# A change to a kernel

A Trainium2 kernel in Tile. Each change is traced through the code before it is run; then its result is given, and at the end why.

## The inputs

From the reference program:

~~~python
D_MODEL = 1024
BATCH = 1
SEQ = 512
DEPTH = 2
GRID_W = 64
CTX_LEN = 256
HEAD_DIM = 64
NORM_EPS = 1e-6
POOL_WIDTH = D_MODEL // 4
POOL_WINDOWS = (2, 4, 8, 16)
POOL_GROUP = POOL_WIDTH // 4
GLA_WIDTH = D_MODEL // 4
GLA_DK = 64
GLA_DV = 64
GLA_HEADS = GLA_WIDTH // GLA_DV
GLA_GATE_RANK = 16
GLA_GATE_NORM = 16.0
GLA_CHUNK = 64
ATTN_WIDTH = D_MODEL // 2
ATTN_Q_HEADS = ATTN_WIDTH // HEAD_DIM
ATTN_KV_HEADS = ATTN_Q_HEADS // 4
ATTN_KV_WIDTH = ATTN_KV_HEADS * HEAD_DIM
Q_BLOCK = 128
ROPE_THETA = 10000.0
MLP_HIDDEN = 4 * D_MODEL
IN_SIZES = (POOL_WIDTH,
            GLA_HEADS * GLA_DK, GLA_HEADS * GLA_DK,
            GLA_WIDTH, GLA_WIDTH,
            GLA_GATE_RANK, GLA_GATE_RANK,
            ATTN_WIDTH, ATTN_KV_WIDTH, ATTN_KV_WIDTH)
IN_WIDTH = sum(IN_SIZES)
MIX_WIDTH = POOL_WIDTH + GLA_WIDTH + ATTN_WIDTH
DEPTH_2 = 1
SSM_EXPAND = 2
SSM_D_INNER = SSM_EXPAND * D_MODEL
SSM_HEAD_DIM = 64
SSM_N_HEADS = SSM_D_INNER // SSM_HEAD_DIM
CONV_K = 4
def setup_inputs(seed=0):
    out = dict(first_inputs(seed))
    for name, value in second_inputs(seed + 1).items():
        if name != "x":
            out[name + "_2"] = value
    return out
def setup_inputs(seed=0):
    import zlib
    import numpy as np
    out = dict(_drawn_inputs(seed))
    spreads = {}
    factors = {'b_gate': 3.379,
     'g_gla': 3.49,
     'g_q': 8.0,
     'g_k': 8.0,
     'norm_mix_post_2': 2.725,
     'ssm_D_2': 7.011}
    for name, (base, spread) in spreads.items():
        noise = np.random.default_rng([zlib.crc32(name.encode()), seed]).standard_normal(out[name].shape)
        drawn = base * np.exp(spread * noise) if base else spread * noise
        out[name] = __import__('jax').numpy.asarray(drawn.astype(out[name].dtype))
    for name, factor in factors.items():
        out[name] = (out[name] * factor).astype(out[name].dtype)
    return out
~~~

## The kernel

This version passes the check below. Parts that the changes do not touch are left out, as marked.

~~~python
import numpy as np
from contextlib import ExitStack, nullcontext
import concourse.bass as bass
import concourse.tile as tile
from concourse import mybir
LAG = 1
F32 = mybir.dt.float32
F32R = mybir.dt.float32r
I8 = mybir.dt.int8
I32 = mybir.dt.int32
AF = mybir.ActivationFunctionType
ALU = mybir.AluOpType
# ... lines 13 to 15 left out
NL = 512
NC = 256
# ... lines 18 to 20 left out
    v = np.asarray(v, np.float32).reshape(-1, 128)
    return v.T
def _pack(w, cols, kb=4):
    K, N = w.shape
# ... lines 25 to 30 stand in the diff
    def add(self, name, arr):
        arr = np.asarray(arr, np.float32)
        assert arr.shape[0] == 128
        arr = arr.reshape(128, -1)
        self.at[name] = (self.n, self.n + arr.shape[1])
        self.parts.append(arr)
        self.n += arr.shape[1]
    def array(self):
        return np.ascontiguousarray(np.concatenate(self.parts, axis=1))
def _bands():
# ... lines 41 to 43 left out
    for gi, w in enumerate((2, 4, 8, 16)):
# ... lines 45 to 60 left out
def _rope():
# ... lines 62 to 64 left out
    for half, pos in enumerate((t // 64, t % 64)):
# ... lines 66 to 73 left out
def prepare(i):
    a = {}
    V = Vecs()
    a["xT"] = np.ascontiguousarray(i["x"][0].T.reshape(8, 128, NL).transpose(1, 0, 2)).reshape(128, -1)
    a["cT"] = np.ascontiguousarray(i["ctx"][0].T.reshape(8, 128, NC).transpose(1, 0, 2)).reshape(128, -1)
    V.add("c", _fm(i["c"][0]))
    V.add("cc", _fm(i["c_ctx"]))
    V.add("c2", _fm(i["c_2"][0]))
    for l in range(2):
        V.add(f"b_mod{l}", _fm(i["b_mod"][l]))
        V.add(f"g_mix{l}", _fm(i["g_mix"][l]))
        V.add(f"g_mlp{l}", _fm(i["g_mlp"][l]))
        V.add(f"s_pool{l}", _fm(i["s_pool"][l]))
        bg = np.asarray(i["b_gate"][l]).reshape(2, 4, 64)
        V.add(f"bg{l}", bg.transpose(0, 2, 1).reshape(128, 4))
        w = np.asarray(i["w_in"][l])
        p, gq, gk, gv, gg, rf, rb, aq, ak, av = np.split(
            w, np.cumsum([256, 256, 256, 256, 256, 16, 16, 512, 128, 128])[:-1], axis=1)
        a[f"w_in{l}"] = _pack(np.concatenate([gv, gk, gq, ak, av, aq, gg, p], axis=1), 256)
# ... lines 93 to 108 left out
    V.add("b_ada", _fm(i["b_ada_2"][0]))
    for n in ("norm_mix_pre", "norm_mix_post", "norm_mlp_pre", "norm_mlp_post"):
        V.add(n, _fm(i[n + "_2"][0]))
    w = np.asarray(i["w_in_2"][0])
    zs, xbc, dt, qkv, zg, b, aa, gs, gd = np.split(
        w, np.cumsum([2048, 4096, 32, 4096, 2048, 16, 16, 1024, 1024])[:-1], axis=1)
    xbc = xbc.reshape(1024, 16, 256)[:, XBC_ORDER].reshape(1024, -1)
    a["w_in2"] = _pack(np.concatenate([qkv, xbc, zg, zs, gd, gs], axis=1), 256)
# ... lines 117 to 121 left out
    V.add("conv", np.stack([_fm(c) for c in conv], axis=-1))
    V.add("conv_b", _fm(i["ssm_conv_b_2"][0]))
# ... lines 124 to 127 left out
    V.add("g_final", _fm(i["g_final"]))
    V.add("ident", np.eye(128, dtype=np.float32))
    j = np.arange(128)
    V.add("triu", (j[:, None] <= j[None]).astype(np.float32))
    V.add("striu", (j[:, None] < j[None]).astype(np.float32))
    half = (j[:, None] // 64) == (j[None] // 64)
    V.add("btriu", (half & (j[:, None] <= j[None])).astype(np.float32))
    first = j[None] < 64
    V.add("tail", np.where(first, -1.0 * (half & (j[:, None] > j[None])), 1.0 * (half & (j[:, None] <= j[None]))))
    V.add("ones", np.ones((128, 128)))
    V.add("power", np.full((128, 1), -0.5))
    comb = np.zeros((128, 2), np.float32)
    comb[::32, 0] = comb[1::32, 1] = 1
    V.add("comb", comb)
    a["vecs"] = V.array()
    lm = np.zeros((128, 7, 128), np.float32)
    for l in range(7):
        s = 1 << l
        lm[:, l] = ((j[:, None] // (2 * s)) == (j[None] // (2 * s))) & ((j[:, None] // s) != (j[None] // s))
    a["lmask"] = lm.reshape(128, -1)
    a["bands"] = _bands()
# ... lines 149 to 155 stand in the diff
    NORM2 = ("gk", "gm", "gG", "dd")
    NORMC = ("cs", "cv", "cr", "ct")
    URGENT = 0
    def __init__(self, ctx, tc, A, at):
        self.ctx, self.tc, self.nc, self.A, self.at = ctx, tc, tc.nc, A, at
        self.n = 0
        self.flip = self.flop = 0
        self.later, self.rate = [], 1
        self.sb = ctx.enter_context(tc.tile_pool(name="sb", bufs=1))
        self.own = self.sb
        self.pp = ctx.enter_context(tc.tile_pool(name="pp", bufs=1, space=PSUM))
        self.dr = ctx.enter_context(tc.tile_pool(name="dr", bufs=1, space=bass.MemoryType.DRAM))
    def t(self, shape, tag, bufs=1, dt=F32):
        self.n += 1
        pool = self.sb if tag in self.SHARED else self.own
        return pool.tile(list(shape), dt, tag=tag, name=f"{tag}_{self.n}", bufs=bufs)
# ... lines 172 to 177 left out
    def ps(self, tag="mm", bufs=2, w=512):
# ... lines 179 to 185 left out
    def vec(self, name):
        lo, hi = self.at[name]
        return self.vecs[:, lo:hi]
    def copy(self, out, in_, eng=None):
        nc = self.nc
        if eng is None:
            self.flip ^= 1
            eng = "a" if self.flip else "v"
        if eng == "a":
            nc.scalar.activation(out, in_, AF.Copy)
        elif eng == "v":
            nc.vector.tensor_copy(out, in_)
        else:
            nc.gpsimd.tensor_copy(out, in_)
    def split(self, src, hi, lo, f=None):
        nc = self.nc
        nc.scalar.activation(hi, src, AF.Copy)
        nc.vector.tensor_tensor(lo, src, hi.bitcast(F32), op=ALU.subtract)
# ... lines 204 to 232 left out
    def dense(self, name, groups, h, n, consume, halves=(0, 1), soon=True):
        for g in groups:
            ps = [self.ps()[:, :n] for _ in range(2)]
            for q in halves:
                hi, lo = self.whalf(name, 2 * g + q, 1024, 4)
                for mb in range(2):
                    c = slice(mb * 128, (mb + 1) * 128)
                    for k in range(4):
                        a = h[(q - halves[0]) * 4 + k]
                        self.mm3(ps[mb], hi[:, k, c], lo[:, k, c], a[0], a[1],
                                 q == halves[0] and k == 0, q == halves[-1] and k == 3)
                    if q == halves[-1]:
                        with self.urgent() if soon else nullcontext():
                            consume(g, mb, ps[mb])
            self.tick(self.rate)
# ... lines 248 to 261 left out
        tag, bufs = self.SIDE
        return self.ps(tag, bufs)[:, :n]
    def squares(self, x, n, tags, gains=(None,)):
# ... lines 265 to 267 left out
        for k in range(8):
            for gain, acc in zip(gains, accs):
                sq = self.w(tags[0], n) if k > 1 else acc[k]
# ... lines 271 to 273 left out
        ps = self.bank(len(gains) * nb)
        out = []
        for i, acc in enumerate(accs):
# ... lines 277 to 290 left out
        ps = self.bank(nb * 128)
# ... lines 292 to 306 left out
    def conditions(self, a, b):
# ... lines 308 to 310 left out
        for j, v in enumerate((a, b)):
# ... lines 312 to 316 left out
    def modulation(self, name, st, bias, part, bank="mm"):
        nc = self.nc
        mod = self.t([128, 8, 2], "mod", 20)
        def piece(gg):
            g = part * 4 + gg
            ps = self.ps(bank, 2 if bank == "mm" else 1)
            n = 4 if bank == "mm" else 2
            for q in range(8 // n):
                raw = self.t([128, 1024], "wraw", 3) if n == 4 else self.t([128, 512], "mraw", 2)
# ... lines 326 to 331 left out
            self.copy(rows, ps[:, :256], "v")
# ... lines 333 to 335 left out
            nc.vector.tensor_tensor(mod[:, 2 * gg:2 * gg + 2], ps[:, 256:260].rearrange("p (a b) -> p a b", b=2),
                                    bias[:, 2 * g:2 * g + 2].unsqueeze(2).to_broadcast([128, 2, 2]), op=ALU.add)
        self.later += [lambda gg=gg: piece(gg) for gg in range(4)]
        return mod
    def tick(self, n=1):
        while n and self.later:
            self.later.pop(0)()
            n -= 1
    def gain(self, mod, j, g):
        t = self.t([128, 8], "gs", 8)
        self.nc.vector.scalar_tensor_tensor(t, mod[:, :, j], 1.0, self.vec(g), op0=ALU.add, op1=ALU.mult)
        return t
    def consts(self):
        nc, A = self.nc, self.A
        n = A["vecs"].shape[1]
        const = self.t([128, n + 224], "const")
        self.vecs = const[:, :n]
# ... lines 353 to 355 left out
        lf = const[:, n:].bitcast(I8)
# ... lines 357 to 359 left out
            nc.sync.dma_start(m, A["lmask"][:, a:b])
            nc.vector.tensor_copy(lf[:, a:b], m)
    def area(self, tag, w=8192):
# ... lines 363 to 375 stand in the diff
                self.copy(out[b + j], ps[:, j * 256:(j + 1) * 256])
        return f
    def dup(self, out, scale):
        nc = self.nc
        def f(b, ps):
            for j in range(2):
                x = self.w("E")
                src = ps[:, j * 256:(j + 1) * 256].rearrange("p (h d) -> p h d", h=4)
                nc.scalar.activation(x.rearrange("p (h a d) -> p h a d", h=4, a=2),
                                     src.unsqueeze(2).to_broadcast([128, 4, 2, 64]), AF.Copy, scale=scale)
# ... lines 386 to 389 left out
                self.copy(out[b + j], tp)
        return f
    def gla_proj(self, l, h, n, o):
        nc = self.nc
        w = self.t([128, 1024], "wraw", 3)[:, :256]
        nc.sync.dma_start(w, self.A[f"w_r{l}"][0])
        ps = self.ps()[:, :n]
# ... lines 397 to 402 left out
        self.copy(o["r"], ps, "a")
        w, ntb = f"w_in{l}", n // 128
        self.tokens(w, 0, h, ntb, self.keep(o["gv"]))
        self.tokens(w, 1, h, ntb, self.dup(o["kd"], 1.0))
        if "qd" in o:
            self.tokens(w, 2, h, ntb, self.dup(o["qd"], 0.125))
    def att_proj(self, l, h, n, o):
        w, ntb = f"w_in{l}", n // 128
        self.tokens(w, 3, h, ntb, self.keep(o["kv"]))
        if "aq0" in o:
            self.tokens(w, 4, h, ntb, self.keep(o["aq0"]))
            self.tokens(w, 5, h, ntb, self.keep(o["aq1"]))
    def rest_proj(self, l, h, n, o):
        w, ntb = f"w_in{l}", n // 128
        self.tokens(w, 6, h, ntb, self.keep(o["gg"]))
        self.tokens(w, 7, h, ntb, self.keep(o["p"]))
    def gla_states(self, l, o, n, init):
# ... lines 420 to 423 left out
        space = self.t([128, 8, 256], "gst")
        bg = self.vec(f"bg{l}")
        o["tot"] = []
        for c in range(nch):
# ... lines 428 to 431 left out
            y, a, B = self.w("K"), self.w("Q"), o["B"][c]
            nc.vector.tensor_tensor(h4(y), h4(zp), bg.unsqueeze(2).to_broadcast([128, 4, 128]), op=ALU.add)
# ... lines 434 to 455 left out
            up = self.sm()
# ... lines 457 to 463 left out
        S = [space[:, c] for c in range(nch)]
# ... lines 465 to 478 left out
    def gla_out(self, l, o, n):
# ... lines 480 to 484 left out
        for c in range(nch):
            B, kd, qd, tot = o["B"][c], o["kd"][c], o["qd"][c], o["tot"][c]
            AT = self.w("AT")
            X = None
            for lv in (6, 5, 4, 3, 2, 1, 0):
                s = 1 << lv
                v = lambda a: a.rearrange("p (g t) -> p g t", t=2 * s)
                E, K, Q = self.w("E"), self.w("K"), self.w("Q")
                up, dn = slice(s, 2 * s), slice(0, s)
# ... lines 494 to 531 left out
                nc.tensor.matmul(op[:, e], h4(QE)[:, hh], o["S"][c][:, e], start=False, stop=True)
# ... lines 533 to 535 left out
            sq = self.w("E", 256)
# ... lines 537 to 539 left out
        rs, tt = self.t([128, 16], "grs", 2), self.t([128, 16], "gtt", 2)
# ... lines 541 to 547 left out
    def gla_gate(self, o, n, out):
# ... lines 549 to 551 left out
        for c in range(nch):
            x, gg = o["gv"][c], o["gg"][c]
            th = self.w("K", 256)
            nc.scalar.activation(th, gg, AF.Tanh, scale=0.5)
            nc.vector.scalar_tensor_tensor(th, th, 1.0, gg, op0=ALU.add, op1=ALU.mult)
            nc.vector.tensor_tensor(e4(th), e4(th), self.ggla.unsqueeze(1).to_broadcast([128, 4, 64]), op=ALU.mult)
            nc.vector.tensor_tensor(x, x, th, op=ALU.mult)
        for j in range(2):
# ... lines 560 to 562 left out
            self.copy(out[j], tp[:, :n])
    def small(self, l):
# ... lines 565 to 570 left out
        nc.sync.dma_start(gr[:, :192], self.A[f"g_rows{l}"].to_broadcast([128, 192]))
# ... lines 572 to 575 left out
        for i, g in enumerate((self.gq, self.gk)):
# ... lines 577 to 580 left out
            for tb in range(4):
                nc.vector.tensor_tensor(r[:, tb, 0], r[:, tb, 0], g, op=ALU.mult)
                for x in range(2):
                    nc.vector.tensor_tensor(sw(r[:, tb, 1])[:, :, x], sw(r[:, tb, 1])[:, :, x], sw(g)[:, :, 1 - x],
# ... lines 585 to 589 left out
    def turn(self, dst, x, nh, g, table, tb):
        nc = self.nc
        xv = x.rearrange("p (h d) -> p h d", h=nh)
        two = lambda a: a.unsqueeze(2).to_broadcast([128, nh, 2, 64])
        if table is None:
            nc.vector.tensor_tensor(dst, two(xv), g.unsqueeze(1).unsqueeze(1).to_broadcast([128, nh, 2, 64]), op=ALU.mult)
# ... lines 596 to 599 left out
        nc.vector.tensor_tensor(hv(a), xv, table[:, tb, 0].unsqueeze(1).to_broadcast([128, nh, 64]), op=ALU.mult)
        r5 = lambda t: t.rearrange("p (h r x i) -> p h r x i", r=2, x=2, i=16)
        sin = table[:, tb, 1].rearrange("p (r x i) -> p r x i", x=2, i=16)
        for xx in range(2):
            nc.vector.tensor_tensor(r5(b)[:, :, :, xx], r5(x)[:, :, :, 1 - xx],
                                    sin[:, :, xx].unsqueeze(1).to_broadcast([128, nh, 2, 16]), op=ALU.mult)
        nc.gpsimd.tensor_tensor(dst, two(hv(a)), two(hv(b)), op=ALU.add)
    def keys(self, l, o, n, table):
# ... lines 608 to 625 stand in the diff
                tp = self.ps("at", 1).rearrange("p (g t) -> p g t", g=2)
            k = o["kv"][tb][:, :128]
            kt = self.w("d", 256)
            self.turn(kt.rearrange("p (h a d) -> p h a d", h=2, a=2), k, 2, self.gk, table, tb)
            for g in range(2):
                nc.tensor.transpose(tp[:, g, tb % 2 * 128:tb % 2 * 128 + 128], kt[:, g * 128:(g + 1) * 128], self.ident)
            if tb % 2:
                t = slice((tb - 1) * 128, (tb + 1) * 128)
# ... lines 634 to 637 left out
        return [(K[:, g], K[g * 64:g * 64 + 64, 2]) for g in range(2)], [x[:, 128:] for x in o["kv"]]
    def keep_values(self, v):
        out = self.take(self.t([128, 256], "vc", 2), 0, 2, 128)
# ... lines 641 to 643 left out
    def attend(self, l, o, n, ksets, table, out):
        nc = self.nc
        ntb = n // 128
        nk = sum(c for _, _, c in ksets)
        sc = self.t([128, 32], "qsc", 2)
        tt = self.t([128, 32], "qtt", 2)
        sv = self.t([128, 32], "qsv", 2)
# ... lines 651 to 657 stand in the diff
        nc.vector.tensor_scalar(sv[:, :m], sv[:, :m], 1.0 / 64, EPS, op0=ALU.mult, op1=ALU.add)
        self.rsqrt(sv[:, :m], sc[:, :m], tt[:, :m])
        nc.vector.tensor_scalar(sc[:, :m], sc[:, :m], 0.125, None, op0=ALU.mult)
        sl = [self.ps("SL", 2) for _ in range(2)]
        sx = self.ps("SC", 1) if len(ksets) == 2 else None
        place = [[sl[side][:, :c] if i == 0 else sx[:, side * 256:side * 256 + 256] for i, (_, _, c) in enumerate(ksets)]
# ... lines 664 to 666 left out
        def queries(g, qb):
# ... lines 668 to 670 left out
            c = (g * ntb + qb) * 4
            nc.gpsimd.tensor_tensor(a4, a4, sc[:, c:c + 4].unsqueeze(2).to_broadcast([128, 4, 64]), op=ALU.mult)
            d = self.w("d")
            self.turn(d.rearrange("p (h a d) -> p h a d", h=4, a=2), aq, 4, self.gq, table, qb)
            tp = self.ps("at", 1)
# ... lines 676 to 682 left out
        def scores(g, qb, hh, q, x, at):
            his, qh = halves(g)[0], q[:, hh * 128:(hh + 1) * 128]
            for i, (kk, _, c) in reversed(list(enumerate(ksets))):
                hi, lo = kk[g]
                nc.tensor.matmul(at[i], qh, hi, start=True, stop=False)
                nc.tensor.matmul(at[i], qh[his], lo, start=False, stop=True)
                nc.vector.tensor_reduce(x[:, i, hh:hh + 1], at[i], axis=AX.X, op=ALU.max, negate=True)
            if len(ksets) == 2:
                nc.vector.tensor_tensor(x[:, 0, hh:hh + 1], x[:, 0, hh:hh + 1], x[:, 1, hh:hh + 1], op=ALU.min)
            return at
        def weights(hh, x, S, op):
# ... lines 694 to 696 left out
            for i in range(len(ksets) - 1, -1, -1):
                c = ksets[i][2]
                e = p[:, done:done + c]
                nc.scalar.activation(e, S[i], AF.Exp, bias=x[:, 0, hh:hh + 1], accum_out=x[:, 2 + i, hh:hh + 1])
                tp = self.ps("at", 1) if c == NL else op[:, 256:]
                for b in range(0, c, 128):
                    nc.tensor.transpose(tp[:, b:b + 128], e[:, b:b + 128], self.ident)
                self.copy(pt[:, done:done + c], tp, "a" if c == NL or hh % 2 else "v")
                done += c
            return pt
        def values(g, qb, hh, x, pt, op, os):
            for b, v in enumerate(vals):
# ... lines 709 to 719 left out
                tp = self.ps("at", 1)
# ... lines 721 to 727 left out
        blocks = [(g, qb) for g in range(2) for qb in range(ntb)]
        ready = {0: queries(*blocks[0])}
        stats, opt, ost, S, pts = {}, {}, {}, {}, {}
        total = len(blocks) * 4
        def first(n):
# ... lines 733 to 737 left out
            S[n] = scores(*blocks[b], hh, ready[b], stats[b], place[n % 2])
            if hh == 0 and b + 1 < len(blocks):
                ready[b + 1] = queries(*blocks[b + 1])
        first(0)
        for n in range(total + LAG):
            first(n + 1)
            if n < total:
# ... lines 745 to 749 left out
                pts[n] = weights(hh, stats[b], S[n], opt[b])
            if n >= LAG:
                b, hh = divmod(n - LAG, 4)
                values(*blocks[b], hh, stats[b], pts[n - LAG], opt[b], ost[b])
    def pool(self, l, o, n, out):
        nc = self.nc
        ntb = n // 128
        sums = [self.ps()[:, :n] for _ in range(2)]
        for pr in range(2):
            ps = sums[pr]
            for half in range(2):
# ... lines 761 to 767 left out
                for tb in range(ntb):
                    v = 0 if tb == 0 else 2 if tb == ntb - 1 else 1
                    t0 = tb * 128
                    more = (tb > 0) + (tb < ntb - 1)
                    nc.tensor.matmul(ps[r, t0:t0 + 128], o["p"][tb][:, ch], bt[:, v * 128:(v + 1) * 128],
                                     start=True, stop=False, skip_group_check=True)
                    if tb > 0:
                        more -= 1
                        nc.tensor.matmul(ps[r, t0:t0 + 8], o["p"][tb - 1][:, ch], bt[:, 384:392],
                                         start=False, stop=(more == 0), skip_group_check=True)
                    if tb < ntb - 1:
                        nc.tensor.matmul(ps[r, t0 + 120:t0 + 128], o["p"][tb + 1][:, ch], bt[:, 392:400],
                                         start=False, stop=True, skip_group_check=True)
        for pr in range(2):
            self.copy(out[pr], sums[pr])
        for pr in range(2):
# ... lines 784 to 805 stand in the diff
    def put(self, x):
        self.nx += 1
        self.xd = self.dr.tile([128, 8 * NL], F32, tag="xd", name=f"xd_{self.nx}", bufs=2)
        for k in range(8):
            self.nc.sync.dma_start(self.xd[:, k * NL:(k + 1) * NL], x[k])
    def residual(self, x, gate):
        nc = self.nc
        def f(mb, ps, first=True, last=True):
            nc.vector.scalar_tensor_tensor(x[mb], ps, gate[:, mb:mb + 1], x[mb], op0=ALU.mult, op1=ALU.add)
        return f
    def block1(self):
# ... lines 817 to 819 left out
        H = self.area("h2", 2048)
        cx = self.take(H, 0, 8, NC)
# ... lines 822 to 830 left out
        def finish(l, j, n, x, hm, hid, tags):
            r = self.residual(x, M[l][2][:, :, j])
            self.dense(f"w_out{l}", range(4), hm, n, lambda g, mb, ps: r(g * 2 + mb, ps))
            side = self.SIDE
            if j:
                self.SIDE = "mm", 2
            self.norm_mod(x, n, self.gain(M[l][4], j, f"g_mlp{l}"), M[l][3][:, :, j], hm, tags)
            self.SIDE = side
            self.mlp(f"w_up{l}", f"w_down{l}", hm, n, hid, tags[3], self.residual(x, M[l][5][:, :, j]))
# ... lines 840 to 850 stand in the diff
        fin = self.gla_states(0, o, NC, None)
        kc, vc = self.keys(0, o, NC, None)
        vc = self.keep_values(vc)
        self.gla_out(0, o, NC)
        mp, mg, ma = self.take(U, 3584, 2, NC), self.take(U, 512, 2, NC), self.take(U, 6144, 4, NC)
        self.attend(0, o, NC, [(kc, vc, NC)], None, ma)
        self.pool(0, o, NC, mp)
        self.gla_gate(o, NC, mg)
# ... lines 859 to 861 left out
        mcd = self.dram([128, 8 * NC], "mcd")
        nc.sync.dma_start(mcd[:, :512], U[:, 3584:4096])
        nc.sync.dma_start(mcd[:, 512:1024], U[:, 512:1024])
# ... lines 865 to 883 stand in the diff
            mp, mg = self.take(U, 7168, 2, NL), self.take(U, 1024, 2, NL)
            self.pool(l, o, NL, mp)
            self.gla_gate(o, NL, mg)
            mix = mp + mg + ma
            if l == 0:
                hc, H = self.pairs(self.area("h0", 4096), 0, 8, NC), self.area("h2", 2048)
                cx = self.take(H, 0, 8, NC)
                nc.sync.dma_start(H, A["cT"])
                for k in range(8):
                    m = self.w("ct", NC)
                    nc.sync.dma_start(m, mcd[:, k * NC:(k + 1) * NC])
# ... lines 895 to 907 stand in the diff
                kc, vc = self.keys(1, o, NC, None)
                vc = self.keep_values(vc)
            else:
                st = self.conditions(self.vec("c2"), self.vec("c2"))
                self.m2 = [self.modulation("w_ada", st, self.vec("b_ada"), i) for i in range(6)]
                self.tick(24)
# ... lines 914 to 921 stand in the diff
                self.x = x
                self.last = self.squares(x, NL, ("E", "K", "Q"), (None, self.vec("g_final")))
    def first_norms(self, x, gs, sh, hs):
# ... lines 925 to 934 left out
        gg = self.t([128, 8], "gg2")
        nc.vector.tensor_tensor(gg, gs, g, op=ALU.mult)
        self.modulate(x, NL, self.spread(r2), gg, sh, hs, tags)
# ... lines 938 to 949 left out
    def gate_pairs(self):
        self.flop ^= 1
        return self.bigpairs() if self.flop else self.hpairs()
    def bigpairs(self):
        out = []
        for _ in range(4):
            out += self.pairs(self.t([128, 16, 128], "big", 4).rearrange("p a b -> p (a b)"), 0, 2, NL)
        return out
    def dram(self, shape, name, bufs=1):
        self.n += 1
        return self.dr.tile(list(shape), F32, tag=name, name=f"{name}_{self.n}", bufs=bufs)
    def conv_silu(self, ps, blk, bias):
        nc = self.nc
        w = lambda j: self.hconv[:, blk * 4 + j:blk * 4 + j + 1]
        raw, acc, u = self.w("fr"), self.w("fa"), self.w("fu")
        with self.urgent():
            nc.scalar.activation(raw, ps, AF.Copy)
        if bias is None:
            nc.scalar.activation(acc, raw, AF.Copy, scale=w(3))
        else:
            nc.scalar.activation(acc, raw, AF.Identity, scale=w(3), bias=bias)
        nc.scalar.activation(u[:, 3:], raw[:, :NL - 3], AF.Copy, scale=w(0))
        for j in (2, 1):
            d = 3 - j
            nc.vector.scalar_tensor_tensor(acc[:, d:], raw[:, :NL - d], w(j), acc[:, d:], op0=ALU.mult, op1=ALU.add)
        nc.gpsimd.tensor_tensor(acc[:, 3:], acc[:, 3:], u[:, 3:], op=ALU.add)
        nc.scalar.activation(u, acc, AF.Tanh)
        nc.vector.scalar_tensor_tensor(acc, u, 1.0, acc, op0=ALU.add, op1=ALU.mult)
        return acc
# ... lines 979 to 1004 left out
        ps = self.ps()[:64, :]
# ... lines 1006 to 1031 left out
        nc.vector.tensor_tensor(la, sp, negA.unsqueeze(1).to_broadcast([128, 4, 48]), op=ALU.mult)
# ... lines 1033 to 1059 left out
    def gdn_inputs(self, h, groups):
        nc = self.nc
        def f(g, mb, ps):
# ... lines 1063 to 1066 left out
            if blk < 8:
                sq = self.w("dn")
# ... lines 1069 to 1075 left out
            if blk < 16:
                sq = self.w("dn")
# ... lines 1078 to 1085 left out
    def gdn_scales(self):
# ... lines 1087 to 1091 left out
        rs, tt = self.t([128, 64], "l2r"), self.t([128, 64], "l2t")
# ... lines 1093 to 1100 left out
        h2 = lambda a: a.rearrange("p c (e r) -> p c e r", r=2)
        mk = lambda nm: self.t([128, 4, 16], nm)
        self.brk2, self.brk, self.eG, self.wrk = mk("brk2"), mk("brk"), mk("eG"), mk("wrk")
        nc.vector.tensor_tensor(h2(self.brk), h2(self.beta), two(self.rk), op=ALU.mult)
        nc.vector.tensor_tensor(h2(self.brk2), h2(self.brk), two(self.rk), op=ALU.mult)
# ... lines 1106 to 1112 left out
        for hg in range(4):
# ... lines 1114 to 1170 left out
    def gdn_join(self, c, st, rd, half):
# ... lines 1172 to 1174 left out
        for hg in range(4):
# ... lines 1176 to 1194 left out
        y, rb, tb = self.ps("gp", 3), self.ps("gp", 3), self.ps("gp", 3)
# ... lines 1196 to 1200 left out
        self.copy(Y[0:32], y[0:32], "v")
        self.copy(Y[64:96], y[64:96], "a")
        for h in range(16):
            nc.tensor.matmul(rb[0:32, col(h, 32)], T[0:32, h, 0:32], Y[0:32, col(h, 32)], start=True, stop=True)
            nc.tensor.matmul(rb[64:96, col(h, 32)], T[64:96, h, 0:32], Y[64:96, col(h, 32)], start=True, stop=True)
            nc.tensor.matmul(tb[32:64, col(h, 32)], Y[0:32, col(h, 32)], T[0:32, h, 0:32], start=True, stop=True)
# ... lines 1207 to 1209 left out
        nc.vector.tensor_scalar(T[32:64, :, 0:32], w3(tb[32:64], 32), -1.0, None, op0=ALU.mult)
        for e in range(2):
# ... lines 1212 to 1216 left out
            self.copy(Y2[0:64], y2[0:64])
# ... lines 1218 to 1221 left out
    def gdn_chunk(self, c, st, S):
# ... lines 1223 to 1225 left out
        for hg in range(4):
            v, kt, at = self.w("dv"), self.w("dk", 256), self.w("da")
            nc.sync.dma_start(v, self.vt[c][:, hg * 512:(hg + 1) * 512])
            nc.sync.dma_start(kt, self.kt[c][:, hg * 256:(hg + 1) * 256])
            nc.sync.dma_start(at, self.atd[c][:, hg * 512:(hg + 1) * 512])
            H = [hg * 4 + j for j in range(4)]
            p4 = lambda a: a.rearrange("p (h e) -> p h e", h=4)
            v4 = v.rearrange("p (j r e) -> p j (r e)", j=2, r=2)
            nc.gpsimd.tensor_tensor(v4, v4, self.irk[:, c, hg * 2:hg * 2 + 2].unsqueeze(2).to_broadcast([128, 2, 256]),
                                    op=ALU.mult)
            if c > 0:
                kq = self.w("gk").rearrange("p (j a t) -> p j a t", j=2, a=2)
                nc.sync.dma_start(kq, self.qkf[:, c, hg * 2:hg * 2 + 2])
                qe = self.w("dq")
                self.broadcast_rows(qe, self.rowG, c * 16 + hg * 4, 4)
                nc.scalar.activation(qe, qe, AF.Exp)
                for j in range(2):
                    q3 = p4(qe)[:, 2 * j:2 * j + 2]
                    nc.gpsimd.tensor_tensor(q3, q3, kq[:, j, 1].unsqueeze(1).to_broadcast([128, 2, 128]), op=ALU.mult)
# ... lines 1245 to 1251 stand in the diff
            vp = gp()
            for j, hh in enumerate(H):
                nc.tensor.matmul(p4(vp)[:, j], d["NT"][:, hh], p4(v)[:, j], start=True, stop=True)
            vn, vd = self.w("dn"), self.w("dd")
            bc = lambda a: a[:, c, hg * 4:hg * 4 + 4].unsqueeze(2).to_broadcast([128, 4, 128])
            if c < 3:
                nc.vector.tensor_tensor(p4(vd), p4(vp), bc(self.wrk), op=ALU.mult)
                up = gp()
                for j in range(2):
                    nc.tensor.matmul(up[:, j * 256:(j + 1) * 256], kt[:, j * 128:(j + 1) * 128],
                                     vd[:, j * 256:(j + 1) * 256], start=True, stop=True)
            nc.vector.tensor_tensor(p4(vn), p4(vp), bc(self.brk2), op=ALU.mult)
            op = gp()
# ... lines 1265 to 1278 stand in the diff
            self.copy(vn, op, "a")
            nc.scalar.activation(vd, vn, AF.Square)
            nc.vector.tensor_reduce(self.sso[:, c, hg * 4:hg * 4 + 4], p4(vd), axis=AX.X, op=ALU.add)
            nc.scalar.dma_start(self.od[c][:, hg * 512:(hg + 1) * 512], vn)
    def gdn(self, h, space):
        nc = self.nc
        self.qkf = self.dram([128, 4, 8, 2, 128], "qkf")
        self.vt, self.kt = self.dram([4, 128, 2048], "vt"), self.dram([4, 128, 1024], "kt")
# ... lines 1287 to 1293 stand in the diff
        for c in range(4):
            if c % 2 == 0:
                self.gdn_prep(c, st)
                self.gdn_prep(c + 1, st)
                rd = self.gdn_solve(c, st)
            if c == 0:
                self.gdn_inputs(h, range(8, 16))
            self.gdn_join(c, st, rd, c % 2)
            self.gdn_chunk(c, st, S)
        rq = self.rq.unsqueeze(3).to_broadcast([128, 4, 8, 2])
        h2 = lambda a: a.rearrange("p c (e r) -> p c e r", r=2)
        r, t = self.t([128, 4, 16], "ors"), self.t([128, 4, 16], "ort")
        nc.vector.tensor_tensor(h2(self.sso), h2(self.sso), rq, op=ALU.mult)
        nc.vector.tensor_tensor(h2(self.sso), h2(self.sso), rq, op=ALU.mult)
        nc.vector.tensor_scalar(self.sso, self.sso, 1.0 / 128, EPS, op0=ALU.mult, op1=ALU.add)
        self.rsqrt(self.sso, r, t)
        nc.vector.tensor_tensor(h2(r), h2(r), rq, op=ALU.mult)
        self.ors = r
    def silu_tokens(self, h, g0, ng, dst, gain):
        nc = self.nc
        for g in range(ng):
            def f(b, ps, g=g):
                hz, th = self.w("fa"), self.w("fr")
# ... lines 1317 to 1319 left out
                if gain is not None:
                    z4 = hz.rearrange("p (j e) -> p j e", j=4)
                    nc.gpsimd.tensor_tensor(z4, z4, gain.unsqueeze(1).to_broadcast([128, 4, 128]), op=ALU.mult)
# ... lines 1323 to 1325 left out
    def sigmoid_gate(self, h, g0, dst):
        nc = self.nc
        def f(g, mb, ps):
            t = self.w("fa")
            nc.scalar.activation(t, ps, AF.Tanh, scale=0.5)
            nc.vector.tensor_scalar(t, t, 0.5, 0.5, op0=ALU.mult, op1=ALU.add)
            nc.scalar.dma_start(dst[(g - g0) * 2 + mb], t)
        self.dense("w_in2", range(g0, g0 + 4), h, NL, f)
    def ssm_inputs(self, h, groups):
        nc = self.nc
        def f(g, mb, ps):
            blk = XBC_ORDER[g - 16] * 2 + mb
# ... lines 1338 to 1346 left out
        self.dense("w_in2", groups, h, NL, f, soon=False)
    def ssm(self, h, space):
        nc = self.nc
        self.xt, self.bt = self.dram([4, 128, 2048], "xt"), self.dram([4, 128, 1024], "bt")
        self.bf, self.cf = self.dram([8, 128, 512], "bf"), self.dram([8, 128, 512], "cf")
        self.yd = self.dram([4, 128, 2048], "yd")
        self.ea = self.t([128, 4, 32], "ea")
        nc.scalar.activation(self.ea, self.cumS, AF.Exp)
        for i in range(4):
# ... lines 1356 to 1362 stand in the diff
        Ab = self.w("gG")
        self.broadcast_rows(Ab, self.rowS, c * 32 + g * 4, 4)
        bb = self.t([128, 1024], ("svN", "svP", "ns0", "ns1")[c])
        B, C, Bt, cm = [bb[:, j * 128:(j + 1) * 128] for j in range(4)]
        xx, xd = bb[:, 512:768], bb[:, 768:]
        nc.sync.dma_start(xx, self.xt[c][:, g * 256:(g + 1) * 256])
        nc.sync.dma_start(B, self.bf[g][:, c * 128:(c + 1) * 128])
# ... lines 1370 to 1374 left out
        bc = lambda a: a.unsqueeze(2).to_broadcast([128, 4, 64])
# ... lines 1376 to 1379 left out
        nc.vector.tensor_tensor(A4, A4, self.cumS[:, c, hs].unsqueeze(2).to_broadcast([128, 4, 128]), op=ALU.subtract)
# ... lines 1381 to 1384 left out
        nc.tensor.matmul(cb, B, C, start=True, stop=True)
        nc.vector.tensor_tensor(cm, cb, self.vec("triu"), op=ALU.mult)
        nc.vector.tensor_tensor(A4, A4, cm.unsqueeze(1).to_broadcast([128, 4, 128]), op=ALU.mult)
# ... lines 1388 to 1400 left out
        if c < 3:
            nc.gpsimd.tensor_tensor(e4(xd), e4(xd), bc(sm[:, 1]), op=ALU.mult)
            up = yo[:, 256:]
            nc.tensor.matmul(up[:, :256], Bt, xd, start=True, stop=True)
            if c == 0:
                self.copy(Sg, up[:, :256], "v")
            else:
                nc.gpsimd.tensor_tensor(e4(Sg), e4(Sg), bc(sm[:, 0]), op=ALU.mult)
                nc.vector.tensor_tensor(Sg, Sg, up[:, :256], op=ALU.add)
    def gdn_gate(self, zd, blocks):
        nc = self.nc
        out = self.gate_pairs()
        for hp in range(blocks.start, blocks.stop, 2):
# ... lines 1414 to 1426 left out
    def ssm_gate(self, zd, groups):
        nc = self.nc
        out = self.gate_pairs()
        for g in groups:
            nw = self.w("dv", 256)
            nc.sync.dma_start(nw, self.A["ssm_nw"][:, g * 256:(g + 1) * 256].to_broadcast([128, 256]))
            ss, r, q = [self.t([128, 4], f"gn{j}", 2) for j in range(3)]
            ys = []
            for c in range(4):
# ... lines 1436 to 1439 left out
                nc.scalar.activation(y[:, 256:], y[:, :256], AF.Square, accum_out=ss[:, c:c + 1])
# ... lines 1441 to 1448 left out
            for j in range(2):
                self.split(tps[j], *out[(g - groups.start) * 2 + j])
        return out
    def up(self, zg, zs, gd, gs, merged):
        nc = self.nc
        take = [lambda: self.gdn_gate(zg, range(0, 8)), lambda: self.gdn_gate(zg, range(8, 16)),
                lambda: self.ssm_gate(zs, range(0, 4)), lambda: self.ssm_gate(zs, range(4, 8))]
        parts = [take[0]()]
        for i in range(4):
            if i < 3:
                parts.append(take[i + 1]())
            gate = (gd, gs)[i // 2]
            def f(g, mb, ps, i=i, gate=gate):
                m = (g % 4) * 2 + mb
                s = self.w("fa")
                nc.sync.dma_start(s, gate[m])
                if i == 0:
                    nc.vector.tensor_tensor(merged[m], ps, s, op=ALU.mult)
                else:
                    nc.vector.tensor_tensor(s, ps, s, op=ALU.mult)
                    nc.gpsimd.tensor_tensor(merged[m], merged[m], s, op=ALU.add)
            self.dense(("w_gdn_up2", "w_ssm_up2")[i // 2], range(i % 2 * 4, i % 2 * 4 + 4), parts[i], NL, f)
    def block2(self):
# ... lines 1472 to 1480 left out
            nc.vector.tensor_scalar(a, a, 0.5, None, op0=ALU.mult)
        x = self.x
        h = self.hpairs()
# ... lines 1484 to 1499 stand in the diff
            self.split(merged[k], *hm[k])
        y = [None] * 8
        def keep(g, mb, ps):
# ... lines 1503 to 1509 stand in the diff
        self.put(x)
        y = [self.w(("dv", "dq", "da", "dn")[k // 2]) for k in range(8)]
        def acc(mb, ps, first, last):
            if first:
# ... lines 1514 to 1521 stand in the diff
    def run(self):
        with ExitStack() as ctx:
            self.WORK, self.NSM, self.SIDE = self.WORK1, 1, ("op", 1)
            self.own = ctx.enter_context(self.tc.tile_pool(name="b1", bufs=1))
            self.ownp = ctx.enter_context(self.tc.tile_pool(name="b1p", bufs=1, space=PSUM))
            self.consts()
            self.block1()
        with ExitStack() as ctx:
            self.WORK, self.NSM, self.SIDE = self.WORK2, 1, ("gp", 3)
            self.own = ctx.enter_context(self.tc.tile_pool(name="b2", bufs=1))
            self.ownp = ctx.enter_context(self.tc.tile_pool(name="b2p", bufs=1, space=PSUM))
            self.block2()
def kernel(**inputs):
    import concourse.bacc as bacc
    from concourse.bass_utils import run_bass_kernel_spmd
    arrays, at = prepare({k: np.asarray(v) for k, v in inputs.items()})
    nc = bacc.Bacc("TRN2", target_bir_lowering=False, num_devices=1)
    A = {k: nc.dram_tensor(f"in_{k}", v.shape, mybir.dt.from_np(v.dtype), kind="ExternalInput").ap()
         for k, v in arrays.items()}
    A["out"] = nc.dram_tensor("out_dram", (128, 8 * NL), F32, kind="ExternalOutput").ap()
    with tile.TileContext(nc, schedule_with_timeline_sim=True) as tc:
        with ExitStack() as ctx:
            Kern(ctx, tc, A, at).run()
# ... lines 1545 to 1547 left out
~~~

## The check

Each version is built for the chip and then run in the instruction-level simulator with its race detector on. The run must end, and the outputs must be finite and agree with the reference within bounds. A version can fail by a data race, a semaphore race, a deadlock, NaN or inf, wrong values, a read of memory that it has not written, or a refusal by the build. The simulator fills memory that was never written with NaN and refuses most reads of bytes that still belong to an earlier tile. Tile gives a tile its slot at its first write; tiles of one tag take their slots in the order in which the code first writes them, while other ready work may be reordered; a deadlock over slots is found when the kernel is built.

## Change 1, to the kernel above

~~~diff
--- before.py
+++ after.py
@@ -25,6 +25,16 @@
     return np.ascontiguousarray(
         w.reshape(K // 1024, 8 // kb, kb, 128, N // cols, cols).transpose(0, 4, 1, 3, 2, 5)
     ).reshape(-1, 128, kb * cols)
+class Pieces:
+    def __init__(self, tiles):
+        self.tiles = tiles
+    def __getitem__(self, key):
+        a, b = key[1].start, key[1].stop
+        for t in self.tiles:
+            if a < t.shape[1]:
+                assert b <= t.shape[1]
+                return t[:, a:b]
+            a, b = a - t.shape[1], b - t.shape[1]
 class Vecs:
     def __init__(self):
         self.parts, self.at, self.n = [], {}, 0
@@ -149,7 +159,7 @@
     a["rope"] = _rope()
     return a, V.at
 class Kern:
-    SHARED = {"const", "wraw", "whi", "wlo", "mod", "gs", "V", "nv", "nr", "nt"}
+    SHARED = {"const", "wraw", "whi", "wlo", "mod", "gs", "nv", "nr"} | {f"V{i}" for i in range(8)}
     WORK1 = dict(E=2, K=2, Q=2, AT=1, QE=1, q=2, d=1, ab=1)
     WORK2 = dict(fa=3, fr=2, fu=2, fy=2, gG=3, gk=2, gm=2, dv=2, dk=2, dq=2, da=2, dn=2, dd=2, jy=2)
     NORM = ("E", "AT", "K", "Q")
@@ -363,13 +373,16 @@
         return self.t([128, w], tag)
     def take(self, area, at, count, n):
         return [area[:, at + i * n:at + (i + 1) * n] for i in range(count)]
+    def blocks(self):
+        return [self.t([128, 512], f"V{i}") for i in range(8)]
     def hpairs(self):
         return (self.pairs(self.area("h0", 4096), 0, 4, NL) + self.pairs(self.area("h1", 2048), 0, 2, NL) +
                 self.pairs(self.area("h2", 2048), 0, 2, NL))
     def pairs(self, area, at, count, n):
-        a = area.bitcast(F32R)
-        return [(a[:, at + 2 * i * n:at + (2 * i + 1) * n], a[:, at + (2 * i + 1) * n:at + (2 * i + 2) * n])
-                for i in range(count)]
+        a = lambda i: area[:, at + i * n:at + (i + 1) * n].bitcast(F32R)
+        return [(a(2 * i), a(2 * i + 1)) for i in range(count)]
+    def ground(self):
+        return Pieces([self.area("U0", 3072), self.area("U1", 2048), self.area("U2", 3072)])
     def keep(self, out):
         def f(b, ps):
             for j in range(2):
@@ -608,18 +621,20 @@
         nc = self.nc
         ntb = n // 128
         ss = self.t([128, 8], "kss", 2)
-        k3 = o["kvs"].rearrange("p (t c) -> p t c", t=ntb)[:, :, :128]
+        k3 = [a.rearrange("p (t c) -> p t c", t=2)[:, :, :128] for a in o["kvs"]]
         sq = self.t([128, 768], "P", 2)[:, :n].rearrange("p (t c) -> p t c", t=ntb)
-        nc.scalar.activation(sq, k3, AF.Square)
+        for i, a in enumerate(k3):
+            nc.scalar.activation(sq[:, 2 * i:2 * i + 2], a, AF.Square)
         nc.vector.tensor_reduce(ss[:, :2 * ntb].rearrange("p (t h) -> p t h", t=ntb),
                                 sq.rearrange("p t (h d) -> p t h d", h=2), axis=AX.X, op=ALU.add)
         m = 2 * ntb
         rs, tt = self.t([128, 8], "krs", 2), self.t([128, 8], "ktt", 2)
         nc.vector.tensor_scalar(ss[:, :m], ss[:, :m], 1.0 / 64, EPS, op0=ALU.mult, op1=ALU.add)
         self.rsqrt(ss[:, :m], rs[:, :m], tt[:, :m])
-        k4 = k3.rearrange("p t (h d) -> p t h d", h=2)
-        nc.vector.tensor_tensor(k4, k4, rs[:, :m].rearrange("p (t h) -> p t h", t=ntb).unsqueeze(3)
-                                .to_broadcast([128, ntb, 2, 64]), op=ALU.mult)
+        for i, a in enumerate(k3):
+            a = a.rearrange("p t (h d) -> p t h d", h=2)
+            nc.vector.tensor_tensor(a, a, rs[:, 4 * i:4 * i + 4].rearrange("p (t h) -> p t h", t=2).unsqueeze(3)
+                                    .to_broadcast([128, 2, 2, 64]), op=ALU.mult)
         K = self.t([128, 3, n], f"K{n}", 512 // n, F32R)
         for tb in range(ntb):
             if tb % 2 == 0:
@@ -651,7 +666,7 @@
         for g in range(2):
             for tb in range(0, ntb, 2):
                 sq = self.t([128, 768], "P", 2)[:, :512]
-                nc.scalar.activation(sq, o[f"aqs{g}"][:, tb * 256:(tb + 2) * 256], AF.Square)
+                nc.scalar.activation(sq, o["aqs"][(g * ntb + tb) // 2], AF.Square)
                 c = (g * ntb + tb) * 4
                 nc.vector.tensor_reduce(sv[:, c:c + 8], sq.rearrange("p (h d) -> p h d", h=8), axis=AX.X, op=ALU.add)
         m = ntb * 8
@@ -784,22 +799,25 @@
             yp = self.ps()[:, :n]
             nc.tensor.matmul(yp, self.wp[:, pr], out[pr], start=True, stop=True)
             nc.scalar.activation(out[pr], yp, AF.Copy, scale=self.vec(f"s_pool{l}")[:, pr:pr + 1])
-    def mlp(self, up, down, h, n, hid, tag, add):
-        nc = self.nc
-        m = len(hid)
-        for q in range(32 // m):
+    def mlp(self, up, down, h, n, hids, tag, add):
+        nc = self.nc
+        at = 0
+        while at < 32:
+            hid = hids[0] if len(hids) == 1 else hids.pop(0)
+            m = len(hid)
             def act(g, mb, ps):
                 r = self.w(tag, n)
                 nc.scalar.activation(r, ps, AF.Relu)
                 nc.gpsimd.tensor_tensor(r, r, r, op=ALU.mult)
-                self.split(r, *hid[(g * 2 + mb) % m])
-            self.dense(up, range(q * m // 2, (q + 1) * m // 2), h, n, act)
-            first = q * m // 8 * 4
+                self.split(r, *hid[g * 2 + mb - at])
+            self.dense(up, range(at // 2, (at + m) // 2), h, n, act)
+            first = at // 8 * 4
             self.dense(down, range(first, first + 4), hid, n,
-                       lambda g, mb, ps: add((g % 4) * 2 + mb, ps, q == 0, q == 32 // m - 1),
-                       (0, 1) if m == 8 else (q % 2,))
-    def fetch(self, area):
-        x = self.take(area, 0, 8, NL)
+                       lambda g, mb, ps: add((g % 4) * 2 + mb, ps, at == 0, at + m == 32),
+                       (0, 1) if m == 8 else (at // 4 % 2,))
+            at += m
+    def fetch(self):
+        x = self.blocks()
         for k in range(8):
             self.nc.sync.dma_start(x[k], self.xd[:, k * NL:(k + 1) * NL])
         return x
@@ -840,11 +858,12 @@
         self.small(0)
         h = self.pairs(self.area("h0", 4096), 0, 8, NC)
         first_norm(0, 1, NC, cx, h, self.NORMC)
-        U = self.area("U")
+        U = self.ground()
         o = dict(gv=self.take(U, 0, 2, 256), kd=self.take(U, 512, 2, 512), qd=self.take(U, 1536, 2, 512),
                  B=self.take(U, 2560, 2, 512), p=self.take(U, 3584, 2, 256), aq0=self.take(U, 4608, 2, 256),
                  aq1=self.take(U, 5120, 2, 256), gg=self.take(U, 5632, 2, 256),
-                 kv=self.take(U, 4096, 2, 256), kvs=U[:, 4096:4608], aqs0=U[:, 4608:5120], aqs1=U[:, 5120:5632])
+                 kv=self.take(U, 4096, 2, 256), kvs=[U[:, 4096:4608]],
+                 aqs=[U[:, 4608:5120], U[:, 5120:5632]])
         self.gla_proj(0, h, NC, o)
         self.att_proj(0, h, NC, o)
         self.rest_proj(0, h, NC, o)
@@ -865,19 +884,19 @@
         nc.sync.dma_start(mcd[:, 1024:], U[:, 6144:7168])
         for l in range(2):
             if l == 0:
-                x = self.fetch(self.area("V", 4096))
-            h, U = self.hpairs(), self.area("U")
+                x = self.fetch()
+            h, U = self.hpairs(), self.ground()
             first_norm(l, 0, NL, x, h, self.NORM)
-            V = self.area("V", 4096)
+            V = self.blocks()
+            quarter = lambda i: [V[i + tb // 2][:, tb % 2 * 256:tb % 2 * 256 + 256] for tb in range(4)]
             o = dict(gv=self.take(U, 0, 4, 256), kd=self.take(U, 1024, 4, 512), qd=self.take(U, 3072, 4, 512),
-                     B=self.take(U, 5120, 4, 512), p=self.take(U, 7168, 4, 256), kv=self.take(V, 0, 4, 256),
-                     aq0=self.take(V, 1024, 4, 256), aq1=self.take(V, 2048, 4, 256), gg=self.take(V, 3072, 4, 256),
-                     kvs=V[:, :1024], aqs0=V[:, 1024:2048], aqs1=V[:, 2048:3072])
+                     B=self.take(U, 5120, 4, 512), p=self.take(U, 7168, 4, 256), kv=quarter(0), aq0=quarter(2),
+                     aq1=quarter(4), gg=quarter(6), kvs=V[:2], aqs=V[2:6])
             self.gla_proj(l, h, NL, o)
             self.att_proj(l, h, NL, o)
             self.gla_states(l, o, NL, fin)
             kl, vl = self.keys(l, o, NL, self.rk)
-            ma = self.take(self.area("ma", 1024), 0, 2, NL) + self.take(V, 1024, 2, NL)
+            ma = self.take(self.area("ma", 1024), 0, 2, NL) + V[2:4]
             self.attend(l, o, NL, [(kl, vl, NL), (kc, vc, NC)], self.rq, ma)
             self.gla_out(l, o, NL)
             self.rest_proj(l, h, NL, o)
@@ -895,13 +914,15 @@
                     self.split(m, *hc[k])
                 for i in range(6):
                     part(1, i, "SC")
-                finish(0, 1, NC, cx, hc, self.pairs(self.area("h1", 2048), 0, 4, NC), self.NORMC)
+                a = self.pairs(self.area("h1", 2048), 0, 4, NC)
+                hids = [a, a, a + self.pairs(self.area("U1", 2048), 0, 4, NC)]
+                finish(0, 1, NC, cx, hc, hids, self.NORMC)
                 self.tick(24)
                 self.small(1)
                 hc = self.pairs(self.area("h0", 4096), 0, 8, NC)
                 first_norm(1, 1, NC, cx, hc, self.NORMC)
                 o = dict(gv=self.take(U, 0, 2, 256), kv=self.take(U, 512, 2, 256), kd=self.take(U, 2048, 2, 512),
-                         B=self.take(U, 3072, 2, 512), kvs=U[:, 512:1024])
+                         B=self.take(U, 3072, 2, 512), kvs=[U[:, 512:1024]])
                 self.gla_proj(1, hc, NC, o)
                 self.att_proj(1, hc, NC, o)
                 fin = self.gla_states(1, o, NC, None)
@@ -914,8 +935,8 @@
             hm = self.hpairs()
             for m, (hi, lo) in zip(mix, hm):
                 self.split(m, hi, lo)
-            x = self.fetch(self.area("V", 4096))
-            finish(l, 0, NL, x, hm, self.pairs(self.area("U"), 0, 8, NL), self.NORM)
+            x = self.fetch()
+            finish(l, 0, NL, x, hm, [self.pairs(self.ground(), 0, 8, NL)], self.NORM)
             if l == 0:
                 self.put(x)
             else:
@@ -1245,7 +1266,7 @@
                 ks = gp()
                 for j in range(2):
                     nc.tensor.matmul(ks[:, j * 256:(j + 1) * 256], kq[:, j, 0],
-                                     S[:, hg * 512 + j * 256:hg * 512 + (j + 1) * 256], start=True, stop=True)
+                                     S[hg][:, j * 256:(j + 1) * 256], start=True, stop=True)
                 for j, hh in enumerate(H):
                     nc.vector.scalar_tensor_tensor(p4(v)[:, j], p4(ks)[:, j], self.eG[:, c, hh:hh + 1], p4(v)[:, j],
                                                    op0=ALU.mult, op1=ALU.add)
@@ -1265,14 +1286,14 @@
             for j, hh in enumerate(H):
                 nc.tensor.matmul(p4(op)[:, j], p4(at)[:, j], p4(vn)[:, j], start=True, stop=(c == 0))
                 if c > 0:
-                    nc.tensor.matmul(p4(op)[:, j], p4(qe)[:, j], S[:, hh * 128:(hh + 1) * 128],
+                    nc.tensor.matmul(p4(op)[:, j], p4(qe)[:, j], S[hg][:, j * 128:(j + 1) * 128],
                                      start=False, stop=True)
             if c < 3:
                 for j, hh in enumerate(H):
-                    sl = S[:, hh * 128:(hh + 1) * 128]
+                    sl = S[hg][:, j * 128:(j + 1) * 128]
                     if c == 0:
                         if j == 0:
-                            self.copy(S[:, hg * 512:(hg + 1) * 512], up)
+                            self.copy(S[hg], up)
                     else:
                         nc.vector.scalar_tensor_tensor(sl, sl, d["eGl"][:, hh:hh + 1], p4(up)[:, j],
                                                        op0=ALU.mult, op1=ALU.add)
@@ -1287,7 +1308,7 @@
         self.atd, self.od = self.dram([4, 128, 2048], "atd"), self.dram([4, 128, 2048], "od")
         self.ssk, self.sso = self.t([128, 4, 8], "ssk"), self.t([128, 4, 16], "sso")
         self.qs = self.ps("se")
-        S = space[:, :2048]
+        S = space
         self.gdn_inputs(h, range(8))
         self.gdn_scales()
         st = {}
@@ -1356,7 +1377,7 @@
             self.ssm_inputs(h, range(16 + 4 * i, 20 + 4 * i))
             for g in (2 * i, 2 * i + 1):
                 for c in range(4):
-                    self.ssm_chunk(c, g, space[:, 2048 + g * 256:2048 + (g + 1) * 256])
+                    self.ssm_chunk(c, g, space[g // 2][:, g % 2 * 256:g % 2 * 256 + 256])
     def ssm_chunk(self, c, g, Sg):
         nc = self.nc
         ea = self.ea
@@ -1484,16 +1505,16 @@
         self.first_norms(x, m[1], m[0], h)
         self.put(x)
         self.small_heads(h)
-        space = self.area("V", 4096)
-        self.gdn(h, space)
-        self.ssm(h, space)
+        space = self.blocks()
+        self.gdn(h, space[:4])
+        self.ssm(h, space[4:])
         zg, zs = self.dram([4, 128, 2048], "zg"), self.dram([4, 128, 2048], "zs")
         self.silu_tokens(h, 32, 8, zg, self.gnw)
         self.silu_tokens(h, 40, 8, zs, None)
         gd, gs = self.dram([8, 128, 512], "gd"), self.dram([8, 128, 512], "gsd")
         self.sigmoid_gate(h, 48, gd)
         self.sigmoid_gate(h, 52, gs)
-        merged = self.take(self.area("V", 4096), 0, 8, NL)
+        merged = self.blocks()
         self.up(zg, zs, gd, gs, merged)
         hm = self.hpairs()
         for k in range(8):
@@ -1503,7 +1524,7 @@
             y[g * 2 + mb] = self.w(("dv", "dq", "da", "dn")[g])
             self.copy(y[g * 2 + mb], ps, "a")
         self.dense("w_out2", range(4), hm, NL, keep)
-        x = self.fetch(self.area("V", 4096))
+        x = self.fetch()
         self.post_norm(y, x, m[2])
         h2 = self.hpairs()
         self.norm_mod(x, NL, m[4], m[3], h2, self.NORM2)
@@ -1514,8 +1535,8 @@
                 self.copy(y[mb], ps, "a")
             else:
                 nc.vector.tensor_tensor(y[mb], y[mb], ps, op=ALU.add)
-        self.mlp("w_mlp_up2", "w_mlp_down2", h2, NL, self.bigpairs(), "fa", acc)
-        x = self.fetch(self.area("V", 4096))
+        self.mlp("w_mlp_up2", "w_mlp_down2", h2, NL, [self.bigpairs()], "fa", acc)
+        x = self.fetch()
         self.post_norm(y, x, m[5])
         for k in range(8):
             nc.sync.dma_start(self.A["out"][:, k * NL:(k + 1) * NL], x[k])
~~~

### Trace

1. The diff, hunk by hunk.
   - `Pieces`: routes a column slice `[:, a:b]` to one of several tiles and asserts that it does not straddle two.
   - `SHARED`: drops `V` and `nt`, adds `V0`..`V7`.
   - `blocks`, `pairs`, `ground`: V becomes eight `[128, 512]` tiles. U becomes U0 (3072), U1 (2048), U2 (3072). `pairs` slices first, then bitcasts.
   - `keys`, `attend`: `kvs` and `aqs` become lists.
   - `mlp`: takes a list `hids` and walks a counter `at`. `fetch`: uses `blocks`.
   - `block1`, context part: `U = self.ground()`, list-valued `kvs`, `aqs`.
   - `block1`, loop: `ground`, `blocks`, `quarter`.
   - `block1`, context MLP: `hids` with an extra `self.area("U1", 2048)`.
   - `finish(l, 0, ...)`: fetch and ground.
   - `gdn_chunk`, `gdn`, `ssm`, `block2`: S and space as lists of blocks.

2. Does any slice straddle a piece? The piece limits are 3072, 5120 and 8192. Context part: gv 0..512, kd 512..1536, qd 1536..2560, B 2560..3072 and 3072..3584, p 3584..4096, kv 4096..4608, aq0 4608..5120, aq1 5120..5632, gg 5632..6144, ma 6144..7168. B splits exactly at 3072, aq0 ends at 5120, and the DMA source `U[:, 6144:7168]` lies in U2. Loop: kd 1024..3072, qd 3072..5120, B 5120..7168, p 7168..8192. All fit, and the assertion holds.

3. `pairs(self.ground(), 0, 8, NL)`: half i sits at 512·i. 3072 and 5120 are multiples of 512, so no half straddles. Closed by `a = lambda i: area[:, at + i * n:at + (i + 1) * n].bitcast(F32R)`.

4. `keys`: with n = 256, `kvs` has one entry of 512 columns, viewed as t=2, and `sq[:, 0:2]` is the whole of it. With n = 512, two entries fill `sq[:, 0:2]` and `sq[:, 2:4]`. `rs[:, 4 * i:4 * i + 4]` holds 2 token blocks × 2 heads. Correct.

5. `attend`: the index `(g * ntb + tb) // 2` gives 0, 1 for ntb = 2 and 0, 1, 2, 3 for ntb = 4. `V[2:6]` is aq0 in V2, V3 and aq1 in V4, V5, matching `quarter(2)` and `quarter(4)`. `ma` reuses `V[2:4]`, the bytes that columns 1024..2048 of the old V gave it. Correct.

6. `mlp` by hand, with `hids` of lengths 4, 4, 8. at = 0: pop, m = 4, up groups 0..1, down groups 0..3 with half (0,). at = 4: pop, m = 4, up groups 2..3, index `g * 2 + mb - at` from 0 to 3, half `4 // 4 % 2` = 1. at = 8: one entry is left, m = 8, up groups 4..7, `first` = 4, both halves. at = 16 and 24 use the same entry, and `at + m == 32` is the last. `dense` calls its consumer before `at` advances, so the closures see the right values. The arithmetic is sound.

7. Which memory does the third entry use? `hids = [a, a, a + self.pairs(self.area("U1", 2048), 0, 4, NC)]`. `area` ends in `return self.t([128, w], tag)`, and `t` calls `pool.tile(..., tag=tag, ..., bufs=bufs)` with bufs = 1. So this is a new tile of tag U1, in the one slot already held by the U1 piece of the loop's `U`. That earlier piece was first written as `qd` (3072..5120) in `gla_proj(0, ...)`. Its last reader so far is `gla_out`, and the mix lives in U0 (1024..2048), U2 (7168..8192), ma and V. At this point the earlier tile could be released.

8. Is the earlier piece touched again? After `finish(0, 1, ...)` the code builds, with the same `U`: `gv=self.take(U, 0, 2, 256), kv=self.take(U, 512, 2, 256), kd=self.take(U, 2048, 2, 512), B=self.take(U, 3072, 2, 512)`. Columns 3072..4096 go through `Pieces` into the loop's U1 tile. gv, kv and kd stay in U0. The printed lines hold no new `U = self.ground()` between the loop top and here; the stretch from the `part(1, i, "SC")` loop to `gla_states(1, o, NC, None)` is fully printed.

9. Is B really accessed? `take` alone only slices. `gla_states` does `y, a, B = self.w("K"), self.w("Q"), o["B"][c]`; the lines that write it are left out. `gla_out` reads `o["B"][c]` and no printed line of the projections fills it, so `gla_states` is its producer. `fin = self.gla_states(1, o, NC, None)` therefore accesses the earlier U1 tile.

10. What orders the two tiles? A tile's release depends on all its accessors, so the earlier U1 tile is released only after the accesses in `gla_states(1, ...)`. The new U1 tile needs that slot at its first write, the `self.split(r, *hid[...])` at at = 8 for hid entries 4 to 7. Those accesses to B follow from `gla_proj(1, hc)`, whose `hc` is `first_norm(1, 1, NC, cx, hc, ...)`, and `cx` is complete only after the down projections at at = 8, 16 and 24, which read the new U1 tile. The new tile waits for the old release, the release waits for B, B waits for `cx`, and `cx` waits for the new tile. That is a cycle with bufs = 1, and no reordering breaks it since each link is a data or slot dependency.

11. Could the old single-tile form have hidden the same thing? There the context MLP used only h1 (`self.pairs(self.area("h1", 2048), 0, 4, NC)`) and no second U tile existed while `U` was live, so late use of `U` at 3072 was harmless. The extra tile is the new element.

12. Remaining places. V blocks: the l = 0 `x` tiles are read by the first norm, then `V = self.blocks()` takes their slots, then the final fetch follows the split of the mix into `hm`; nothing uses old V pieces after it. The final `ground()` at `finish(l, 0, ...)` comes after the last printed use of U. `S[hg][:, j * 128...]` equals old column `hh * 128` with hh = hg·4 + j. `space[g // 2]` over four blocks covers g = 0..7. `merged` and `x` in `block2` are written before use. Footprint is unchanged: U pieces sum to 8192 columns and V pieces to 4096.

13. Weighing: the only fault found is the slot cycle on tag U1, certain on every schedule and met at the build, before any value is computed. The index rewrites hold. The forecast is a deadlock over the U1 slot, with B of the second context pass keeping the earlier tile alive.

Verdict before the run: it deadlocks (chance of passing: 4 in 100).

### Result

The version deadlocked.

~~~text
DeadlockException: Deadlock detected!
Tile V2_1452_8740 (needed by I-8748, InstDMACopy from kernel.py::822) is waiting for a slot of tag 'V2' of pool 'sb' (bufs=1); all of that tag's slots are held by V2_410_2080.
Tile V3_1453_8741 (needed by I-8749, InstDMACopy from kernel.py::822) is waiting for a slot of tag 'V3' of pool 'sb' (bufs=1); all of that tag's slots are held by V3_411_2081.
Tile h2_1449_8721 (needed by I-8734, InstActivation from kernel.py::212) is waiting for a slot of tag 'h2' of pool 'b1' (bufs=1); all of that tag's slots are held by h2_857_5099.
Tile bt_2266_14362 (needed by I-14363, InstDMACopy from kernel.py::778) is waiting for a slot of tag 'bt' of pool 'b1' (bufs=1); all of that tag's slots are held by bt_2265_14348.
Tile h1_1448_8720 (needed by I-8730, InstActivation from kernel.py::212) is waiting for a slot of tag 'h1' of pool 'b1' (bufs=1); all of that tag's slots are held by h1_872_5139.
Tile U1_873_5140 (needed by I-6648, InstActivation from kernel.py::212) is waiting for a slot of tag 'U1' of pool 'b1' (bufs=1); all of that tag's slots are held by U1_385_2002.
Tile ct_1159_6741 (needed by I-6742, InstActivation from kernel.py::810) is waiting for a slot of tag 'ct' of pool 'b1' (bufs=2); all of that tag's slots are held by ct_1143_6645, ct_1144_6662.
Tile mm_1167_6785 (needed by I-6794, InstMatmult from kernel.py::240) is waiting for a slot of tag 'mm' of pool 'pp' (bufs=2); all of that tag's slots are held by mm_1151_6689, mm_1152_6690.
Tile whi_1184_6876 (needed by I-6879, InstActivation from kernel.py::230) is waiting for a slot of tag 'whi' of pool 'sb' (bufs=2); all of that tag's slots are held by whi_1170_6788, whi_1173_6819.
Tile wraw_1200_6994 (needed by I-6997, InstDMACopy from kernel.py::229) is waiting for a slot of tag 'wraw' of pool 'sb' (bufs=3); all of that tag's slots are held by wraw_1183_6875, wraw_1186_6906, wraw_1197_6963.
[cut]
~~~

## Trying a fix

Steps 7 to 10 found this fault: U1_873_5140, needed by I-6648, waits for U1_385_2002, which the later B at 3072 keeps alive. The message is cut. B must leave U1. Columns 5120..6144 in U2 are free after gla_out, clear of the mix at 7168..8192.

~~~diff
--- before.py
+++ after.py
@@ -923,5 +923,5 @@
                 first_norm(1, 1, NC, cx, hc, self.NORMC)
                 o = dict(gv=self.take(U, 0, 2, 256), kv=self.take(U, 512, 2, 256), kd=self.take(U, 2048, 2, 512),
-                         B=self.take(U, 3072, 2, 512), kvs=[U[:, 512:1024]])
+                         B=self.take(U, 5120, 2, 512), kvs=[U[:, 512:1024]])
                 self.gla_proj(1, hc, NC, o)
                 self.att_proj(1, hc, NC, o)
~~~

With B in U2, the loop's U1 tile has no user after gla_out, so the MLP tile takes its slot without waiting for cx. B's two 512-column slices fit in U2 and miss the mix at 7168..8192; gv, kv, kd and the mix in U0 stay disjoint. No space is added. The remaining risk is a second fault that the deadlock hid, such as the move of nt out of SHARED. Chance of passing: 87 in 100.

The patched version passed the check.

The run confirms that, with B in U2, no slot deadlock remains and the values agree; the patched version was not run on a chip. The patch cures the fault and keeps the early claim of U1 for the context MLP. In exchange, B now needs the U2 tile. The run does not test the other hunks one by one, nor the move of `nt` out of `SHARED` on its own. The printed code shows no other place to mend.

## Why change 1 failed

The rule that decides the case: a tag's slot is not given on while its tile still has accesses to come. It comes from the release of a tile, which depends on all its accessors, and U1 has one slot.

In the kernel before the change U was one tile and the context MLP used h1 alone, so no second tile claimed its slot before the last use of `U`.

On a chip. The build stops while the instructions are being ordered, so no program exists and nothing reaches a chip.

The trace in hindsight. Steps 7 to 10 decided it, and they hold: a second U1 tile, B at 3072 to 4096 in the first, and `cx` between them. Recounted, the pieces end at 3072, 5120 and 8192, and the counter runs 0, 4, 8, 16, 24, as steps 2 and 6 have it.

Step 9 rested on left-out lines of `gla_states`. The patched version moves only B and passes, which bears out that B is accessed there. It keeps every other hunk, and no second fault showed in the check.

To carry over. When one scratch tile is split into separately tagged tiles so that a piece can be claimed early, list every later slice of the old view and see which piece it falls in. With one slot, a later use that depends on the new claimant's result deadlocks.
